# A change to a kernel

A Trainium2 kernel in raw Bass. Each change is traced through the code before it is run; then its result is given, and at the end why.

## The inputs

From the reference program:

~~~python
D_MODEL = 1024
BATCH = 1
SEQ = 256
DEPTH = 2
GRID_W = 64
Q_BLOCK = 128
HEAD_DIM = 64
ROPE_THETA = 10000.0
EPS = 1e-6
NEG_INF = -1e30
A_HEADS = 8
A_KV_HEADS = 2
B_HEADS = 8
B_BRANCHES = ((128, 1), (512, 4), (2048, 16))
NUM_BUCKETS = 32
REL_MAX_DISTANCE = 1024
C_HEADS = 16
C_Q_RANK = 256
C_KV_RANK = 128
C_NOPE_DIM = 64
C_ROPE_DIM = 32
C_V_DIM = 64
D_FF = 4 * D_MODEL
A_Q_W = A_HEADS * HEAD_DIM
A_KV_W = A_KV_HEADS * HEAD_DIM
B_W = B_HEADS * HEAD_DIM
AB_IN_W = A_Q_W + 2 * A_KV_W + 3 * B_W
AB_OUT_IN = A_Q_W + B_W
C_DOWN_W = C_Q_RANK + C_KV_RANK + C_ROPE_DIM
C_QK_DIM = C_NOPE_DIM + C_ROPE_DIM
C_OUT_IN = C_HEADS * C_V_DIM
N_EVEN = (DEPTH + 1) // 2
N_ODD = DEPTH // 2
N_EVEN_2 = (DEPTH + 1) // 2
N_ODD_2 = DEPTH // 2
MIX_WIDTH = D_MODEL
HALF = MIX_WIDTH // 2
ML_HEADS = 4
ML_HD = HALF // ML_HEADS
ML_CHUNK = 64
FOX_HEADS = 8
FOX_HD = HALF // FOX_HEADS
FOX_QBLOCK = 128
SSM_HEADDIM = 64
SSM_HEADS = HALF // SSM_HEADDIM
SSM_GROUPS = 2
SSM_CONV = 4
def setup_inputs(seed=0):
    out = dict(first_inputs(seed))
    for name, value in second_inputs(seed + 1).items():
        if name != "x":
            out[name + "_2"] = value
    return out
def setup_inputs(seed=0):
    import zlib
    import numpy as np
    out = dict(_drawn_inputs(seed))
    spreads = {}
    factors = {'norm_mix_g': 7.033,
     'a_q_norm_g': 8.0,
     'a_k_norm_g': 8.0,
     'c_q_norm_g': 8.0,
     'c_kv_norm_g': 8.0,
     'ev_ml_norm_2': 8.0,
     'od_conv_b_2': 8.0,
     'od_d_skip_2': 8.0,
     'od_ssm_norm_2': 8.0,
     'od_pool_b_2': 8.0,
     'od_pool_scale_2': 3.003,
     'ffn_conv_b_2': 6.512}
    for name, (base, spread) in spreads.items():
        noise = np.random.default_rng([zlib.crc32(name.encode()), seed]).standard_normal(out[name].shape)
        drawn = base * np.exp(spread * noise) if base else spread * noise
        out[name] = __import__('jax').numpy.asarray(drawn.astype(out[name].dtype))
    for name, factor in factors.items():
        out[name] = (out[name] * factor).astype(out[name].dtype)
    return out
~~~

## The kernel

This version passes the check below. Parts that the changes do not touch are left out, as marked.

~~~python
import math
from contextlib import ExitStack
import numpy as np
import concourse.bass as bass
import concourse.mybir as mybir
F32 = mybir.dt.float32
F32R = mybir.dt.float32r
ACT = mybir.ActivationFunctionType
ALU = mybir.AluOpType
AX = mybir.AxisListType
P = 128
T = 256
TT = T // P
# ... lines 14 to 19 left out
RMS_EPS, LN_EPS = 1e-6, 1e-5
ALPHA = 4.0 ** 0.25
RAW, CUT = 3, 4
AHEAD = 3
CW = 2048
# ... lines 25 to 31 stand in the diff
START, _n = {}, 0
for _name, _k in STREAM:
    START[_name] = _n
    _n += _k
CHUNKS = _n
PARTS = [("mix_g", 16), ("mlp_g", 16), ("final_g", 8), ("aq_g", 1), ("aq_gs", 1), ("ak_g", 1), ("ak_gs", 1),
# ... lines 38 to 45 left out
NPAR = _n
# ... lines 47 to 53 left out
def build(nc, x, stream, params, consts, onehot, logc, relb, evb_row, ln_rows, pool_w, pool_mat, vec_row, vec_scratch, out):
    with ExitStack() as ctx:
# ... lines 56 to 58 left out
        def S(name):
            if name not in sems:
                sems[name] = ctx.enter_context(nc.semaphore(name))
            return sems[name]
        bank = [ctx.enter_context(nc.psum_tensor(f"bank{b}", [P, 512], F32)) for b in range(8)]
        raw = sb("raw", [P, RAW, CW])
        w_hi = sb("w_hi", [P, CUT, 8, 256], F32R)
        w_lo = sb("w_lo", [P, CUT, 8, 256], F32R)
        xs = sb("xs", [P, DT, 2, T], F32R)
        xs_hi, xs_lo = xs[:, :, 0, :], xs[:, :, 1, :]
        h = sb("h", [P, DT, T])
        par = sb("par", [P, NPAR])
# ... lines 71 to 75 left out
        tb = sb("tb", [P, 2, 512])
# ... lines 77 to 92 left out
        sq = carve(2048, "p (k t) -> p k t", t=T)
        yb = carve(2048, "p (k t) -> p k t", t=T)
        prob = carve(1024, "p (b n) -> p b n", b=2)
        probT = carve(1024, "p (b n) -> p b n", b=2)
        prob3 = [prob[:, 0, :], prob[:, 1, :], tb[:, 0, :]]
        prob4 = [prob[:, 0, :], prob[:, 1, :], tb[:, 0, :], tb[:, 1, :]]
        r_q, eps_col = small[:, 24:40], small[:, 16:18]
        mixer = used[0]
        qa = carve(1536, "p (k t) -> p k t", t=T)
        qb = carve(2048, "p (k t) -> p k t", t=T)
# ... lines 103 to 109 stand in the diff
        vc = carve(2048, "p (s n) -> p s n", s=TT)
        used[0] = mixer
        ef = carve(5120, "p (k t) -> p k t", t=T)
        ve = carve(2048, "p (s n) -> p s n", s=TT)
        evb = yb.rearrange("p k t -> p (k t)")[:, 0:1024]
# ... lines 115 to 138 left out
        r_bc, eps_s, r_col = rstd[:, :], mu[:, :], small[:, 60:62]
# ... lines 140 to 152 left out
        def pc(name, i=0, rows=P):
            return par[0:rows, COL[name] + i:COL[name] + i + 1]
        def cc(name, n, rows=P):
            return con[0:rows, CC[name]:CC[name] + n]
        eye, ones = cc("eye", 128), cc("ones", 128)
        def over(ap, n, where=1):
            if where == 1:
                return ap.unsqueeze(1).to_broadcast([ap.shape[0], n, ap.shape[1]])
            return ap.unsqueeze(2).to_broadcast([ap.shape[0], ap.shape[1], n])
# ... lines 162 to 170 left out
        fills = [0] * 8
# ... lines 172 to 174 left out
        made = {}
        def claim(pe, key):
            while turn[0] % 8 >= rotating[0]:
                turn[0] += 1
            b = turn[0] % 8
            turn[0] += 1
            return claim_bank(pe, key, b)
        def claim_bank(pe, key, b):
            if fills[b]:
                pe.wait_ge(S(f"bank{b}_drained"), fills[b])
# ... lines 185 to 188 left out
        def filled(ins, key):
            b = made[key][0]
            fcount[b] += 1
            ins.then_inc(S(f"bank{b}_filled"), 1)
            made[key][2:] = [f"bank{b}_filled", fcount[b]]
        def filled_by_chunk(key, c):
            made[key][2:] = ["chunk_used", c + 1]
        def full(eng, key):
            b, _, s, n = made[key]
            eng.wait_ge(S(s), n)
            return bank[b]
        def drained(ins, key):
            return ins.then_inc(S(f"bank{made[key][0]}_drained"), 1)
# ... lines 202 to 207 stand in the diff
            mm = nc.tensor.matmul
            def chunk(c):
                pe.wait_ge(S("w_lo_ready"), c + 1)
                return w_hi[:, c % CUT], w_lo[:, c % CUT]
            def used_up(ins):
                ins.then_inc(S("chunk_used"), 1)
            def three(out, lh, ll, rh, rl, start, stop):
                mm(out, lh, rh, start=start, stop=False, skip_group_check=True)
                mm(out, lh, rl, start=False, stop=False, skip_group_check=True)
                return mm(out, ll, rh, start=False, stop=stop, skip_group_check=True)
            def dense(name, rows, first=0, tiles=2, wait=None, pairs=False, tiles_in=tuple(range(8)), between=lambda i: None,
                      after=lambda i: None, src=(xs_hi, xs_lo)):
                for i in range(first, rows):
                    c = START[name] + i
                    hi, lo = chunk(c)
                    o = claim(pe, (name, i))
                    nt = tiles if i == rows - 1 else 2
                    stepwise = i == 0 and wait is not None
                    order = [(j, k) for k in tiles_in for j in range(nt)] if stepwise else \
                        [(j, k) for j in range(nt) for k in range(8)]
                    for j, k in order:
                        if not stepwise and (j, k) == (1, 0):
                            between(i)
                        if stepwise and pairs and j == 0 and k % 2 == 0:
                            pe.wait_ge(S("xs_ready"), XS[wait] - 3 + tiles_in.index(k) // 2)
                        if stepwise and not pairs and j == 0:
                            pe.wait_ge(S("xs_ready"), XS[wait] - 7 + tiles_in.index(k))
                        s = slice(j * P, (j + 1) * P)
                        last = three(o[:, j * T:(j + 1) * T], hi[:, k, s], lo[:, k, s], src[0][:, k, :],
                                     src[1][:, k, :], start=(k == tiles_in[0] and not j) if stepwise else k == 0, stop=(k == 7))
                    used_up(last)
                    filled_by_chunk((name, i), c)
                    after(i)
            def dense_beside(name, rows, first=0, wait=None, tiles_in=tuple(range(8))):
                for i in range(first, rows):
                    c = START[name] + i
                    hi, lo = chunk(c)
                    o = [claim(pe, (name, i)), claim(pe, (name, i, "second"))]
                    stepwise = i == 0 and wait is not None
                    order = [(j, k) for k in tiles_in for j in range(2)] if stepwise else [(j, k) for j in range(2) for k in range(8)]
                    for j, k in order:
                        if stepwise and j == 0 and k % 2 == 0:
                            pe.wait_ge(S("xs_ready"), XS[wait] - 3 + tiles_in.index(k) // 2)
                        s = slice(j * P, (j + 1) * P)
                        mm(o[j][:, :], hi[:, k, s], xs[:, k, :, :].rearrange("p a t -> p (a t)"), start=(k == tiles_in[0]), stop=False,
                           skip_group_check=True)
# ... lines 254 to 259 left out
            def half_piece(name, part, j, src):
                c = START[name] + 2 * part + j // 4
                hi, lo = half_views(c)
                key = (name, part, j // 2)
# ... lines 264 to 275 left out
            def last_half(name, i, src, wait, sums=lambda: None):
                c = START[name] + 2
                hi, lo = half_views(c)
# ... lines 279 to 287 left out
                hi, lo = half_views(c + 1)
# ... lines 289 to 314 left out
            def down_by_tokens(name, kt, ready, i):
                chunks, o = 2 * kt // 4, {}
                for c in range(chunks):
                    hi, lo = half_views(START[name] + c)
                    steps = [(u, t) for u in range(4) for t in range(TT)] if c < chunks - 1 else \
                        [(u, t) for t in range(TT) for u in range(4)]
                    for u, t in steps:
                        n, k = divmod(4 * c + u, kt)
                        key = (name, 2 * n + t)
# ... lines 324 to 334 left out
            def token_major(name, blocks, wait):
                for n in range(blocks):
                    o = [claim(pe, (name, n, t)) for t in range(TT)]
                    for kb in range(2):
                        c = START[name] + 2 * n + kb
                        hi, lo = chunk(c)
                        hi = hi.rearrange("p a b -> p (a b)").rearrange("p (k n) -> p k n", k=4)
                        lo = lo.rearrange("p a b -> p (a b)").rearrange("p (k n) -> p k n", k=4)
# ... lines 343 to 350 left out
            def down(name, kt, ready, per, after):
                for c in range(kt * 4 // 8):
                    hi, lo = chunk(START[name] + c)
                    for u in range(8 * c, 8 * c + 8):
                        n, k = divmod(u, kt)
                        if n == 0 and k % per == 0:
                            pe.wait_ge(S("hidden_ready"), ready + k // per + 1)
# ... lines 358 to 369 left out
            def token_sums(i):
                o = claim(pe, ("ssq", i))
                pe.wait_ge(S("squares_summed"), i + 1)
                for j in range(2):
                    last = mm(o[:, 0:T], ones, squares[:, j * T:(j + 1) * T], start=(j == 0), stop=(j == 1))
                if i in (0, 2, 4):
                    for t in range(TT):
                        for j in range(2):
                            last = mm(o[:, T + t:T + t + 1], squares[:, j * T + t * P:j * T + (t + 1) * P], ones[:, 0:1],
                                      start=(j == 0), stop=(j == 1))
                filled(last, ("ssq", i))
            def project(name, wait):
                dense(name, 4, wait=wait, src=(xo_hi, xo_lo))
# ... lines 383 to 425 stand in the diff
                o = claim(pe, ("vb", n)) if t == 0 else bank[made[("vb", n)][0]]
                s = slice(t * P, (t + 1) * P)
                for k in range(8):
                    last = three(o[:, t * T:(t + 1) * T], xs_hi[:, k, s], xs_lo[:, k, s], hi[:, k, :], lo[:, k, :],
                                 start=(k == 0), stop=(k == 7))
# ... lines 431 to 437 stand in the diff
            def b_tile(n, j):
                c = START["b_qk"] + n if n < 3 else START["b_qk3"]
                hi, lo = chunk(c)
                o = claim(pe, ("b_qk", n)) if j == 0 else bank[made[("b_qk", n)][0]]
                s = slice(j * P, (j + 1) * P)
                for k in range(8):
                    last = three(o[:, j * T:(j + 1) * T], hi[:, k, s], lo[:, k, s], xs_hi[:, k, :], xs_lo[:, k, :],
# ... lines 445 to 448 left out
            def first_half(name, m, wait):
                c = START[name] + m // 2
                hi, lo = (x.rearrange("p a b -> p (a b)").rearrange("p (j k n) -> p j k n", j=4, k=4) for x in chunk(c))
                if m == 0:
                    pe.wait_ge(S("xs_ready"), XS[wait] - 4)
# ... lines 454 to 464 left out
            def second_half(name, k, wait, tiles):
                c = START[name] + 2 + (k - 4) // 2
                hi, lo = (x.rearrange("p a b -> p (a b)").rearrange("p (k j n) -> p k j n", k=2, j=8) for x in chunk(c))
                pe.wait_ge(S("xs_ready"), XS[wait] - 7 + k)
# ... lines 469 to 481 left out
            def pair_scores(name, p, q, k, gate=None):
                o = [claim(pe, (name, "S", 2 * p + e)) for e in range(2)]
                last = [None, None]
                for t in range(TT):
                    for e in range(2):
                        i = 2 * p + e
                        last[e] = mm(o[e][:, t * T:(t + 1) * T], q(i)[:, t * P:(t + 1) * P], k(i), start=gate is None or t == 0,
                                     stop=gate is None, skip_group_check=gate is not None)
                if gate:
                    for t in range(TT):
                        for e in range(2):
                            row, rows = gate(2 * p + e)
                            last[e] = mm(o[e][:, t * T:(t + 1) * T], row, rows, start=False, stop=(t == 1), skip_group_check=True)
                for e in range(2):
                    filled(last[e], (name, "S", 2 * p + e))
# ... lines 497 to 505 left out
            def pair_values(name, p, base, v, probT=probT):
                for e in range(2):
                    evacuated(pe, (name, "T", 2 * p + e))
                o = claim(pe, (name, "O", p))
                for s in range(TT):
                    for e in range(2):
                        last = mm(o[64 * e:64 * e + 64, 0:T], v(2 * p + e, s), probT[:, e, s * T:(s + 1) * T],
                                  start=(s == 0), stop=(s == 1))
                last.then_inc(S("pair_pv"), 1)
                made[(name, "O", p)][2:] = ["pair_pv", base // 2 + p + 1]
            def ab_step(p):
                if p < 4:
                    pe.wait_ge(S("qa_ready"), p // 2 + 1)
                    pe.wait_ge(S("ka_ready"), 1)
# ... lines 520 to 526 stand in the diff
                    b_tile(0, 0)
                elif p < 4:
                    b_tile(p - 1, 1)
                elif p == 4:
                    v_tile(1, 1)
# ... lines 532 to 549 left out
                elif p == 8:
                    second_half("ab_out", 6, "ab", range(4))
                if p == 1:
                    evacuated(pe, "va")
                elif p in (5, 7):
                    evacuated(pe, ("vb", (p - 5) // 2))
# ... lines 556 to 562 stand in the diff
                    second_half("ab_out", 7, "ab", range(8))
            for p in range(9):
                ab_step(p)
            def opened(name, wait, banks, sums):
                for i in range(4):
# ... lines 568 to 570 left out
                    hi, lo = (x.rearrange("p a b -> p (a b)").rearrange("p (k j n) -> p k j n", k=2, j=8) for x in chunk(c))
                    pe.wait_ge(S("xs_ready"), XS[wait] - 3 + i)
# ... lines 573 to 588 left out
            dense("c_down", 3, tiles=1, wait="n2", pairs=True, between=lambda c: token_sums(2) if c == 1 else None)
# ... lines 590 to 599 left out
            def uq(n):
                c = START[f"c_uq{n // 4}"]
                hi, lo = (x.rearrange("p a b -> p (a b)").rearrange("p (k n) -> p k n", k=2) for x in chunk(c))
# ... lines 603 to 613 left out
            def kn(n):
                hi, lo = (x.rearrange("p a b -> p (a b)") for x in chunk(START["c_ukv"]))
# ... lines 616 to 621 left out
            def c_values(n):
                c = START["c_ukv"]
                hi, lo = (x.rearrange("p a b -> p (a b)") for x in chunk(c))
# ... lines 625 to 894 left out
        def _(act):
            af = nc.scalar.activation
            chain = [0]
            def link(ins):
                chain[0] += 1
                ins.then_inc(S("act_chain"), 1)
                act.wait_ge(S("act_chain"), chain[0])
            def cut(c):
                if c >= CHUNKS:
                    return
                act.wait_ge(S(f"raw{c % RAW}"), 16 * (c // RAW + 1))
                if c >= CUT:
                    act.wait_ge(S("chunk_used"), c - CUT + 1)
                af(w_hi[:, c % CUT].rearrange("p a b -> p (a b)"), raw[:, c % RAW, :], ACT.Copy)\
                    .then_inc(S("w_hi_ready"), 1)
# ... lines 910 to 918 left out
            def high_pair(n, src, g):
                for j in range(2):
                    ins = af(xs_hi[:, 2 * n + j, :], src[:, j * T:(j + 1) * T], ACT.Copy,
                             scale=pc(g[0], g[1] + 2 * n + j))
                ins.then_inc(S("xs_hi"), 1)
            def square_pair(n, src):
                af(sums[:, :] if n == 0 else squares, src, ACT.Square).then_inc(S("pair_squared"), 1)
# ... lines 926 to 965 left out
            def norm(i):
                g, b, p0 = ln_par(i)
                for t in range(TT):
# ... lines 969 to 974 left out
                    if i == 8:
                        key = last_piece(i, 0, t)
                        drained(af(token_half(0, t), by_tile(bank[made[key][0]][:, :]), ACT.Identity, **factor), key)
                        continue
                    key = last_piece(i, 1, t)
                    o = bank[made[key][0]]
                    for n in PAIRS if t == 0 else (0, 1):
                        src = token_pair(n, t) if n < 2 else by_tile(o[:, (n - 2) * T:(n - 1) * T])
# ... lines 983 to 987 left out
                def affine(n):
                    o = full(act, ("turn", i, n))
                    for j in range(2):
                        k = 2 * n + j
                        af(o[:, j * T:(j + 1) * T], o[:, j * T:(j + 1) * T], ACT.Identity, bias=pc(b, p0 + k),
                           scale=pc(g, p0 + k)).then_inc(S("affine_act"), 1)
# ... lines 994 to 1006 left out
            def mlp(name, opened=False):
                hb = HT[name]
                def high(i):
                    act.wait_ge(S("squared"), SQ[name] + i + 1)
                    af(hT_hi[:, 2 * i:2 * i + 2, :].rearrange("p a b -> p (a b)"), bank[made[(name, i)][0]][:, :],
                       ACT.Copy).then_inc(S("hidden_hi"), 1)
                for i in range(17):
                    if i >= 1:
                        high(i - 1)
                    if i < 16:
# ... lines 1017 to 1019 left out
                        if opened and i < 6:
# ... lines 1021 to 1023 left out
                            af(tb[:, i % 2, :], o[:, :], ACT.Relu).then_inc(S("relu"), 1)
                        else:
                            evacuated(act, (name, i, "second"))
                            af(o[:, :], tb[:, i % 2, :], ACT.Relu).then_inc(S("relu"), 1)
# ... lines 1028 to 1030 left out
            def gated(name, layer):
                def first(i):
# ... lines 1033 to 1035 left out
                    for j in range(2):
                        t = 22 * j + i
                        af(gate[i % 2][:, j * T:(j + 1) * T], tb[:, i % 2, j * T:(j + 1) * T], ACT.Identity,
                           bias=pc("fcb", 44 * layer + t), scale=pc("fcw", 132 * layer + 88 + t)).then_inc(S("tap2"), 1)
# ... lines 1040 to 1042 left out
                for i in range(23):
# ... lines 1044 to 1046 left out
                    if i >= 1:
# ... lines 1048 to 1050 left out
                        af(hT_hi[:, a, :], gate[a % 2][:, 0:T], ACT.Copy).then_inc(S("hidden_hi"), 1)
# ... lines 1052 to 1057 left out
                        load_rows(n)
            def chunks(name, n):
                for i in range(n):
                    cut(START[name] + i + AHEAD)
# ... lines 1062 to 1098 stand in the diff
            warm(ACT.Exp)
            act.wait_ge(S("vec_stored"), 16)
            for t in range(TT):
                for a in range(4):
                    src = bass.AP(vec_scratch.tensor, 255 - P * t - 32 * a, [[511, 32], [512 * 32, 8], [1, T]])
                    act.dma_start(biasB[32 * a:32 * a + 32, :, t, :], src).then_inc(S("bias_loaded"), 16)
            def v_copies(n):
# ... lines 1106 to 1108 left out
                drained(ins, ("vb", n))
# ... lines 1110 to 1114 left out
                    pair_exps("AB", p, 0, lambda i, t: r_q[:, 2 * i + t:2 * i + t + 1])
                elif p < 8:
                    pair_exps("AB", p, 0)
# ... lines 1118 to 1140 left out
            for n, g in enumerate([("cq_g", 0), ("ckv_g", 0)]):
# ... lines 1142 to 1144 left out
                ins.then_inc(S("xs_hi"), 1)
                act.wait_ge(S("xs_ready"), XS["cq"] - 1 + n)
                drained(af(c_sq[:, 2 * n:2 + n, :].rearrange("p a b -> p (a b)"), o[:, 0:(2 - n) * T], ACT.Square),
# ... lines 1148 to 1339 left out
        def _(dve):
            v = nc.vector
            chain = [0]
            def link(ins):
                chain[0] += 1
                ins.then_inc(S("dve_chain"), 1)
                dve.wait_ge(S("dve_chain"), chain[0])
            xh = [0]
            def rest(dst, src, hi):
                xh[0] += 1
                dve.wait_ge(S("xs_hi"), xh[0])
                return v.tensor_tensor(dst, src, hi.bitcast(F32), ALU.subtract)
            def low_pair(n, src, g):
                xh[0] += 1
                dve.wait_ge(S("xs_hi"), xh[0])
                for j in range(2):
                    k = 2 * n + j
                    ins = v.scalar_tensor_tensor(xs_lo[:, k, :], src[:, j * T:(j + 1) * T], pc(g[0], g[1] + k),
                                                 xs_hi[:, k, :].bitcast(F32), ALU.mult, ALU.subtract)
                ins.then_inc(S("xs_ready"), 1)
# ... lines 1360 to 1397 left out
            def norm(i, factor=None):
                def piece(n, t):
# ... lines 1400 to 1415 left out
                    at = 12 * t + 6 * n
# ... lines 1417 to 1451 left out
                key = last_piece(i, 1, 1)
# ... lines 1453 to 1483 left out
            def fold(name, i):
                for j, key in enumerate([(name, i), (name, i, "second")]):
                    o = full(dve, key)
                    ins = v.tensor_reduce(tb[:, i % 2, j * T:(j + 1) * T], o[:, :].rearrange("p (a t) -> p t a", a=2), AX.X, ALU.add)
                    if j or name in HT2:
                        drained(ins, key)
            def mlp(name, norm_of):
                hb = HT[name]
                def low(i):
# ... lines 1493 to 1498 left out
                    v.engine_nop().then_inc(S("hidden_ready"), 1)
                for i in range(17):
# ... lines 1501 to 1504 left out
                    if i < 16:
                        dve.wait_ge(S("relu"), SQ[name] + i + 1)
                        o = bank[made[(name, i)][0]]
                        v.tensor_tensor(o[:, :], tb[:, i % 2, :], o[:, :], ALU.mult).then_inc(S("squared"), 1)
                    if i == 2:
                        inverse_square(norm_of)
            def gated(name, layer):
                hb, tp = HT[name], TAP[name]
                for i in range(23):
# ... lines 1514 to 1527 left out
                    if i < 22:
# ... lines 1529 to 1531 left out
                        for tap in (1, 2):
                            for j in range(2):
                                ti = 22 * j + i
                                ins = v.scalar_tensor_tensor(t[:, j, tap:T], u[:, j, 0:T - tap],
                                                             pc("fcw", 132 * layer + 44 * (2 - tap) + ti),
                                                             t[:, j, tap:T], ALU.mult, ALU.add)
                                if (tap, j) == (2, 1):
                                    ins.then_inc(S("tapped"), 1)
                                else:
                                    link(ins)
            def hb2(name):
# ... lines 1543 to 1560 stand in the diff
            dve.wait_ge(S("rooted"), 1)
# ... lines 1562 to 1605 stand in the diff
                for i in (2 * p, 2 * p + 1):
                    b = base + i
                    o = full(dve, (name, "S", i))
                    nm = small[:, 2 * (b % 4):2 * (b % 4) + 2]
# ... lines 1610 to 1617 left out
            def pair_probs(name, p, base):
                for i in (2 * p, 2 * p + 1):
# ... lines 1620 to 1625 left out
                    v.tensor_tensor(pr, pr, over(rc, T, 2), ALU.mult).then_inc(S("prob_ready"), 1)
                    dve.wait_ge(S("prob_ready"), b + 1)
            def pair_low(name, p, dst, xs0):
                o = full(dve, (name, "O", p))
                drained(rest(dst[1][:, xs0 + p, :], o[:, 0:T], dst[0][:, xs0 + p, :]), (name, "O", p))
                evacuated(dve, (name, "O", p))
                v.engine_nop().then_inc(S("xs_ready"), 1)
# ... lines 1633 to 1980 left out
            for n in range(2):
                o = bank[made[("pool", n)][0]]
                xh[0] += 1
                dve.wait_ge(S("xs_hi"), xh[0])
# ... lines 1985 to 1988 left out
                v.engine_nop().then_inc(S("xs_ready"), 1)
# ... lines 1990 to 2009 left out
        def _(pool):
            def low(c, slot_r, slot_c):
                pool.wait_ge(S("w_hi_ready"), c + 1)
# ... lines 2013 to 2022 left out
            for c in range(CHUNKS // body * body, CHUNKS):
                low(c, c % RAW, c % CUT)
            evacuated(pool, last_piece(8, 0, 0))
            pool.wait_ge(S("ln_rows_loaded"), 16 * 4)
            first = token_half(0, 0)
            nc.gpsimd.tensor_tensor(first, first, ln_g[:, 0:4, :], ALU.mult).then_inc(S("first_gained"), 1)
            pool.wait_ge(S("first_gained"), 1)
# ... lines 2030 to 2039 stand in the diff
            sp.dma_start(prob.rearrange("p b n -> p (b n)")[0:8, 512:1024], logc).then_inc(S("const_loaded"), 16)
            sp.dma_start(tb[0:32, 0, 0:8], relb).then_inc(S("const_loaded"), 16)
            sp.dma_start(pw[:, :, :], pool_w).then_inc(S("const_loaded"), 16)
            body = RAW * CUT
            rounds = (CHUNKS - RAW) // body
            with nc.sync.Fori(0, rounds) as i:
                for j in range(body):
                    sp.wait_ge(S("w_lo_ready"), i * body + j + 1)
                    sp.dma_start(raw[:, j % RAW, :], stream[bass.ds(i * body + j + RAW, 1)].rearrange("a p n -> (a p) n"))\
                        .then_inc(S(f"raw{j % RAW}"), 16)
            for c in range(RAW + rounds * body, CHUNKS):
                sp.wait_ge(S("w_lo_ready"), c - RAW + 1)
                sp.dma_start(raw[:, c % RAW, :], stream[c]).then_inc(S(f"raw{c % RAW}"), 16)
            for n, t, done, count in ((1, 0, "result_dve", 1), (0, 0, "result_pool", 1), (1, 1, "result_dve", 2),
                                      (0, 1, "result_dve", 3)):
                sp.wait_ge(S(done), count)
                sp.dma_start(out[:, 4 * n:4 * n + 4, t * P:(t + 1) * P], token_half(n, t)).then_inc(S("stored"), 16)
            sp.wait_ge(S("stored"), 16 * 4)
# ... lines 2058 to 2107 left out
        full = np.where((q[:, None] <= q[None, :]) & (q[:, None] > q[None, :] - w), 1 / np.minimum(q + 1, w).astype(f)[None, :], 0)
        full = full - np.eye(T, dtype=f)
        mat[:, g, 0:T], mat[:, g, T:] = full[:P], full[P:, P:]
    return c, onehot, np.ascontiguousarray(np.broadcast_to(logc, (8, 512))), mat
def by_output(w):
    n = w.shape[1]
    return w.reshape(8, P, n // 256, 256).transpose(2, 1, 0, 3).reshape(-1, P, CW)
def by_unit(w):
    kt = w.shape[0] // P
    return w.reshape(kt, P, 4, 256).transpose(2, 0, 1, 3).reshape(-1, 8, P, 256).transpose(0, 2, 1, 3).reshape(-1, P, CW)
# ... lines 2118 to 2120 left out
def by_input_half(w):
    first = w[:512].reshape(4, P, 2, 4, P).transpose(2, 1, 3, 0, 4).reshape(2, P, CW)
    second = w[512:].reshape(2, 2, P, 8, P).transpose(0, 2, 1, 3, 4).reshape(2, P, CW)
    return np.concatenate([first, second])
def by_opened(w):
    return np.concatenate([w[:, :1024].reshape(4, 2, P, 8, P).transpose(0, 2, 1, 3, 4).reshape(4, P, CW), by_output(w[:, 1024:])])
# ... lines 2127 to 2131 left out
def padded(*parts, width):
    w = np.concatenate(parts, 1)
    return np.concatenate([w, np.zeros((w.shape[0], width - w.shape[1]), w.dtype)], 1)
def lay_out(i):
    ab = i["ab_w_in"][0]
    qa, ka, va, qb, kb, vb = np.split(ab, np.cumsum([512, 128, 128, 512, 512]), axis=1)
# ... lines 2138 to 2145 left out
    ukv = i["c_w_ukv"][0].reshape(128, 16, 128)
    ukv = np.concatenate([ukv[:, :, :64].reshape(128, 1024), ukv[:, :, 64:].reshape(128, 1024)], 1)[None]
    ev = i["ev_w_in_2"][0]
    cuts = np.cumsum([512, 512, 512, 512, 4, 4, 512, 512, 512])
    mq, mk, mv, mo, mi, mf, fq, fk, fv, ff = np.split(ev, cuts, axis=1)
    bq, bk, bv, bo, bi, bf, bfq, bfk, bfv, bff = np.split(i["ev_b_in_2"][0], cuts)
# ... lines 2152 to 2162 stand in the diff
        "gates": by_output(padded(padded(mf, ff, width=128), mi, width=256)),
        "ev_mv": by_block(mv), "ev_fv": by_block(fv), "ev_qk": by_output(np.concatenate([mq, mk], 1)),
        "ev_mo": by_output(mo), "ev_fqk": by_output(np.concatenate([x[:, P * n:P * n + P] for n in range(4) for x in (fq, fk)], 1)),
        "ev_out": by_half(i["ev_w_out_2"][0], 0), "fup0": by_output(up[0]), "fdown0": by_token_unit(i["ffn_w_down_2"][0]),
        "dt": by_output(padded(dt, width=256)), "od_xbc": by_output(xbc), "od_pool": by_block(pl), "od_z": by_output(z),
        "od_out": by_half(i["od_w_out_2"][0], 1), "fup1": by_output(up[1]), "fdown1": by_token_unit(i["ffn_w_down_2"][1]),
# ... lines 2169 to 2171 left out
    stream = np.concatenate([parts[name] for name, _ in STREAM])
    par = np.zeros((P, NPAR), np.float32)
# ... lines 2174 to 2226 left out
~~~

## The check

Each version is built for the chip and then run in the instruction-level simulator with its race detector on. The run must end, and the outputs must be finite and agree with the reference within bounds. A version can fail by a data race, a semaphore race, a deadlock, NaN or inf, wrong values, a read of memory that it has not written, or a refusal by the build. The simulator fills memory that was never written with NaN and refuses most reads of bytes that still belong to an earlier tile. The race detector takes semaphore waits and drains, with what follows from them, as order. Queue order serves between TensorE's matmuls and transposes, except in the row-tile case below; on another engine it does not order a compute instruction's write after an earlier compute instruction's read, whatever the distance. It also counts as data races, when nothing orders them, two engines on one PSUM bank and 32-partition quadrant, reads included; two matmuls from different row tiles of one tiling mode into one bank and quadrant; and two Pool instructions in which different Q7 cores both read or both write the same 16 partitions, the cores being counted from each operand's start partition. A wait on an engine's compute instruction covers its earlier compute instructions. Most reads of SBUF or PSUM bytes last written under another tensor's name are refused, padding included.

## Change 1, to the kernel above

~~~diff
--- before.py
+++ after.py
@@ -25,7 +25,7 @@
 PIECES = 4
 PAIRS = (0, 2, 1, 3)
 TILES = (0, 1, 4, 5, 2, 3, 6, 7)
-STREAM = [("ab_k", 1), ("ab_q", 2), ("va", 1), ("vb", 1), ("b_qk", 3), ("vb1", 1), ("b_qk3", 1), ("ab_out", 4), ("up0", 16), ("down0", 16),
+STREAM = [("ab_kv", 1), ("ab_q", 2), ("vb", 1), ("b_qk", 3), ("vb1", 1), ("b_qk3", 1), ("ab_out", 4), ("up0", 16), ("down0", 16),
           ("c_down", 3), ("c_uq0", 1), ("c_ukv", 1), ("c_uq1", 1), ("c_out", 4), ("up1", 16), ("down1", 16),
           ("gates", 1), ("ev_mv", 2), ("ev_qk", 4), ("ev_mo", 2), ("ev_fv", 2), ("ev_fqk", 4), ("ev_out", 4), ("fup0", 22), ("fdown0", 11),
           ("dt", 1), ("od_xbc", 4), ("od_pool", 2), ("od_z", 2), ("od_out", 4), ("fup1", 22), ("fdown1", 11)]
@@ -103,7 +103,7 @@
         v0 = carve(1280, "p (s n) -> p s n", s=TT)
         biasB = carve(4096, "p (h t k) -> p h t k", h=8, t=TT)
         lg = carve(1024, "p (b n) -> p b n", b=2)
-        k_std = sq[:, 4:6, :]
+        raws = yb[:, 0:6, :]
         used[0] = mixer
         qc = carve(4096, "p (k t) -> p k t", t=T)
         kc = carve(4096, "p (k t) -> p k t", t=T)
@@ -202,6 +202,9 @@
         def evacuated(eng, key):
             b, n, _, _ = made[key]
             eng.wait_ge(S(f"bank{b}_drained"), n)
+        for n in range(4):
+            fills[3 + n] += 1
+            made[("x_gained", n)] = [3 + n, fills[3 + n], None, None]
         block = ctx.enter_context(nc.Block())
         @block.tensor
         def _(pe):
@@ -383,43 +386,59 @@
             def keep_gate_banks(name):
                 rotating[0] = 6
                 gate_free[name] = fills[6:8]
-            pe.wait_ge(S("base_loaded"), 32)
-            def sums_and_bias(c):
-                if c == 0:
-                    token_sums(0)
-                    pe.wait_ge(S("const_loaded"), 16 * 5)
-                    o = claim(pe, "relb")
-                    filled(mm(o[0:8, :], tb[0:32, 0, 0:8], probT.rearrange("p b n -> p (b n)")[0:32, 0:512],
-                              start=True, stop=True), "relb")
+            def high_products(c, key, first):
+                pe.wait_ge(S("w_hi_ready"), c + 1)
+                o = claim(pe, key)
+                if first:
+                    for src, ready in ((xs_hi, "xs_hi"), (xs_lo, "xs_ready")):
+                        for k in range(8):
+                            if k % 2 == 0:
+                                pe.wait_ge(S(ready), k // 2 + 1)
+                            for j in range(2):
+                                mm(o[:, j * T:(j + 1) * T], w_hi[:, c % CUT, k, j * P:(j + 1) * P], src[:, k, :],
+                                   start=(src is xs_hi and k == 0 and j == 0), stop=False, skip_group_check=True)
                 else:
-                    pe.wait_ge(S("ka_sq"), 1)
-                    o = claim(pe, "ka_ssq")
-                    filled(mm(o[:, :], cc("blk", 128), sq[:, 4:6, :].rearrange("p k t -> p (k t)"), start=True, stop=True), "ka_ssq")
-                    swapped(2)
+                    for j in range(2):
+                        for k in range(8):
+                            for src in (xs_hi, xs_lo):
+                                mm(o[:, j * T:(j + 1) * T], w_hi[:, c % CUT, k, j * P:(j + 1) * P], src[:, k, :],
+                                   start=(src is xs_hi and k == 0 and j == 0), stop=False, skip_group_check=True)
+            def low_products(c, key):
+                _, lo = chunk(c)
+                o = bank[made[key][0]]
+                for j in range(2):
+                    for k in range(8):
+                        last = mm(o[:, j * T:(j + 1) * T], lo[:, k, j * P:(j + 1) * P], xs_hi[:, k, :], start=False, stop=(k == 7),
+                                  skip_group_check=True)
+                used_up(last)
+                filled_by_chunk(key, c)
             def swapped(n):
                 o = claim(pe, ("qa_swap", n))
-                filled(mm(o[:, :], cc("perm", 128), qa[:, 2 * n:2 * n + 2, :].rearrange("p k t -> p (k t)"),
-                          start=True, stop=True), ("qa_swap", n))
-            dense("ab_k", 1, wait="n0", pairs=True)
-            dense("ab_q", 2, between=sums_and_bias)
-            hi, lo = chunk(START["va"])
+                if n == 2:
+                    filled(mm(o[:, 0:T], cc("perm", 128), raws[:, 4, :], start=True, stop=True), ("qa_swap", n))
+                else:
+                    filled(mm(o[:, :], cc("perm", 128), raws[:, 2 * n:2 * n + 2, :].rearrange("p k t -> p (k t)"),
+                              start=True, stop=True), ("qa_swap", n))
+            high_products(START["ab_kv"], ("ab_kv", 0), True)
+            low_products(START["ab_kv"], ("ab_kv", 0))
+            high_products(START["ab_q"], ("ab_q", 0), False)
+            pe.wait_ge(S("base_loaded"), 16)
+            token_sums(0)
+            pe.wait_ge(S("const_loaded"), 16 * 5)
+            o = claim(pe, "relb")
+            filled(mm(o[0:8, :], tb[0:32, 0, 0:8], probT.rearrange("p b n -> p (b n)")[0:32, 0:512], start=True, stop=True), "relb")
+            low_products(START["ab_q"], ("ab_q", 0))
+            high_products(START["ab_q"] + 1, ("ab_q", 1), False)
+            pe.wait_ge(S("ka_copied"), 1)
+            pe.wait_ge(S("ka_sq"), 1)
+            o = claim(pe, "ka_ssq")
+            filled(mm(o[:, 0:T], cc("blk", 128), sq[:, 4, :], start=True, stop=True), "ka_ssq")
+            swapped(2)
             o = claim(pe, "va")
             for t in range(TT):
-                for k in range(8):
-                    s = slice(t * P, (t + 1) * P)
-                    last = three(o[:, t * P:(t + 1) * P], xs_hi[:, k, s], xs_lo[:, k, s], hi[:, k, 0:P], lo[:, k, 0:P],
-                                 start=(k == 0), stop=(k == 7))
-            used_up(last)
-            filled_by_chunk("va", START["va"])
-            pe.wait_ge(S("qa_sq"), 1)
-            swapped(0)
-            swapped(1)
-            o = claim(pe, "qa_sums")
-            for t in range(TT):
-                for n in range(4):
-                    last = mm(o[:, 4 * n + t:4 * n + t + 3:2], sq[:, n, t * P:(t + 1) * P], cc("blk", 128)[:, 0:128:64],
-                              start=True, stop=True)
-            filled(last, "qa_sums")
+                last = nc.tensor.transpose(o[:, t * P:(t + 1) * P], raws[:, 5, t * P:(t + 1) * P], eye)
+            filled(last, "va")
+            low_products(START["ab_q"] + 1, ("ab_q", 1))
             def v_tile(n, t):
                 c = START[("vb", "vb1")[n]]
                 hi, lo = chunk(c)
@@ -431,7 +450,18 @@
                 if t == 1:
                     used_up(last)
                     filled_by_chunk(("vb", n), c)
+            pe.wait_ge(S("qa_copied"), 1)
+            swapped(0)
             v_tile(0, 0)
+            pe.wait_ge(S("qa_copied"), 2)
+            swapped(1)
+            pe.wait_ge(S("qa_sq"), 2)
+            o = claim(pe, "qa_sums")
+            for t in range(TT):
+                for n in range(4):
+                    last = mm(o[:, 4 * n + t:4 * n + t + 3:2], sq[:, n, t * P:(t + 1) * P], cc("blk", 128)[:, 0:128:64],
+                              start=True, stop=True)
+            filled(last, "qa_sums")
             v_tile(0, 1)
             def half(ap, i):
                 return ap[64 * (i % 2):64 * (i % 2) + 64]
@@ -520,7 +550,7 @@
                 elif p < 8:
                     evacuated(pe, ("b_qk", p - 4))
                 if p < 4:
-                    pair_scores("AB", p, lambda i: half(qa, i)[:, i // 2, :], lambda i: half(qa, i)[:, 4 + i // 4, :])
+                    pair_scores("AB", p, lambda i: half(qa, i)[:, i // 2, :], lambda i: half(qa, i)[:, 4, :])
                 elif p < 8:
                     pair_scores("AB", p, lambda i: half(qb, i)[:, i // 2 - 4, :], lambda i: half(qb, i)[:, i // 2, :])
                 if p == 0:
@@ -556,7 +586,7 @@
                 if p == 8:
                     turn[0] += 4
                 if p >= 1:
-                    pair_values("AB", p - 1, 0, (lambda i, s: v0[:, s, 64 * (i // 4):64 * (i // 4) + 64]) if p <= 4 else
+                    pair_values("AB", p - 1, 0, (lambda i, s: v0[:, s, 64 * (i % 2):64 * (i % 2) + 64]) if p <= 4 else
                                 (lambda i, s: v0[:, s, 64 * i - 384:64 * i - 320]))
                 if p == 8:
                     second_half("ab_out", 6, "ab", range(4, 8))
@@ -1062,37 +1092,40 @@
             def pair_of_h(n):
                 return h[:, 2 * n:2 * n + 2, :].rearrange("p a b -> p (a b)")
             cut(0)
-            act.wait_ge(S("x_loaded"), 16)
-            act.wait_ge(S("base_loaded"), 32)
+            act.wait_ge(S("par_loaded"), 16)
             for n in range(4):
+                act.wait_ge(S("x_loaded"), 16 * (n // 2 + 1))
                 high_pair(n, pair_of_h(n), ("mix_g", 0))
+            square_pair(0, pair_of_h(0))
+            square_pair(1, pair_of_h(1))
             cut(1)
-            for n in range(4):
-                if n >= 2:
-                    act.wait_ge(S("squares_free"), n - 1)
-                square_pair(n, pair_of_h(n))
+            act.wait_ge(S("squares_free"), 1)
+            square_pair(2, pair_of_h(2))
             cut(2)
+            act.wait_ge(S("squares_free"), 2)
+            square_pair(3, pair_of_h(3))
             warm(ACT.Sqrt)
             act.wait_ge(S("const_loaded"), 16 * 5)
-            for n, (table, g) in enumerate([("cosA", "aq_g"), ("sinA", "aq_gs"), ("cosA", "ak_g"), ("sinA", "ak_gs")]):
-                ins = af(lg[:, n // 2, n % 2 * T:(n % 2 + 1) * T], cc(table, T), ACT.Copy, scale=pc(g))
+            for n, (table, g) in enumerate([("cosA", "ak_g"), ("sinA", "ak_gs"), ("cosA", "aq_g"), ("sinA", "aq_gs")]):
+                at = (n + 2) % 4
+                ins = af(lg[:, at // 2, at % 2 * T:(at % 2 + 1) * T], cc(table, T), ACT.Copy, scale=pc(g))
             ins.then_inc(S("tables"), 1)
-            cut(START["ab_k"] + AHEAD)
             act.wait_ge(S("ka_copied"), 1)
-            af(sq[:, 4:6, :], qa[:, 4:6, :], ACT.Square).then_inc(S("ka_sq"), 1)
+            af(sq[:, 4, :], raws[:, 4, :], ACT.Square).then_inc(S("ka_sq"), 1)
             root_of_sums(0)
-            cut(START["ab_q"] + AHEAD)
+            cut(START["ab_kv"] + AHEAD)
             evacuated(act, "relb")
             act.dma_start(vec_row, prob.rearrange("p b n -> p (b n)")[0:8, 0:512]).then_inc(S("row_stored"), 16)
-            cut(START["ab_q"] + 1 + AHEAD)
             act.wait_ge(S("ka_mean"), 1)
             o = bank[made["ka_ssq"][0]]
-            drained(af(k_std.rearrange("p a b -> p (a b)"), o[:, :], ACT.Sqrt), "ka_ssq")
-            act.wait_ge(S("qa_copied"), 1)
-            af(sq[:, 0:4, :], qa[:, 0:4, :], ACT.Square).then_inc(S("qa_sq"), 1)
+            af(o[:, 0:T], o[:, 0:T], ACT.Sqrt).then_inc(S("k_rooted"), 1)
+            cut(START["ab_q"] + AHEAD)
+            for n in range(2):
+                act.wait_ge(S("qa_copied"), n + 1)
+                af(sq[:, 2 * n:2 * n + 2, :], raws[:, 2 * n:2 * n + 2, :], ACT.Square).then_inc(S("qa_sq"), 1)
+            cut(START["ab_q"] + 1 + AHEAD)
             act.wait_ge(S("row_stored"), 16)
             act.dma_start(vec_scratch, vec_row.unsqueeze(1).to_broadcast([8, 32, 512])).then_inc(S("vec_stored"), 16)
-            chunks("va", 1)
             cut(START["vb"] + AHEAD)
             act.wait_ge(S("r_mean"), 1)
             af(r_q, r_q, ACT.Sqrt, scale=64.0).then_inc(S("r_rooted"), 1)
@@ -1543,18 +1576,30 @@
                 return HT2[name]
             dve.wait_ge(S("base_loaded"), 32)
             link(v.memset(small[:, :], 0.0))
+            dve.wait_ge(S("par_loaded"), 16)
             for n in range(4):
-                low_pair(n, h[:, 2 * n:2 * n + 2, :].rearrange("p a b -> p (a b)"), ("mix_g", 0))
+                dve.wait_ge(S("x_loaded"), 16 * (n // 2 + 1))
+                o = bank[made[("x_gained", n)][0]]
+                for j in range(2):
+                    ins = v.tensor_scalar(o[:, j * T:(j + 1) * T], h[:, 2 * n + j, :], pc("mix_g", 2 * n + j), None, ALU.mult)
+                ins.then_inc(S("x_scaled"), 1)
+                dve.wait_ge(S("x_scaled"), n + 1)
+                rest(xs_lo[:, 2 * n:2 * n + 2, :], o[:, :].rearrange("p (a b) -> p a b", a=2),
+                     xs_hi[:, 2 * n:2 * n + 2, :]).then_inc(S("xs_ready"), 1)
+                dve.wait_ge(S("xs_ready"), n + 1)
+                drained(v.engine_nop(), ("x_gained", n))
             for n in range(1, 4):
                 add_squares(0, n)
                 if n < 3:
                     v.engine_nop().then_inc(S("squares_free"), 1)
             def pair_of(n, ap=qa):
                 return ap[:, 2 * n:2 * n + 2, :]
-            o = full(dve, ("ab_k", 0))
-            drained(v.tensor_copy(pair_of(2).rearrange("p a b -> p (a b)"), o[:, :]), ("ab_k", 0))
-            evacuated(dve, ("ab_k", 0))
-            v.engine_nop().then_inc(S("ka_copied"), 1)
+            ka = qa[:, 4, :]
+            tabs = [lg[:, 0, 0:T], lg[:, 0, T:2 * T], lg[:, 1, 0:T], lg[:, 1, T:2 * T]]
+            o = full(dve, ("ab_kv", 0))
+            v.tensor_copy(raws[:, 4:6, :].rearrange("p a b -> p (a b)"), o[:, :]).then_inc(S("ka_copied"), 1)
+            dve.wait_ge(S("tables"), 1)
+            drained(v.tensor_tensor(ka, o[:, 0:T], tabs[2], ALU.mult), ("ab_kv", 0))
             o = full(dve, "relb")
             drained(v.tensor_tensor(prob.rearrange("p b n -> p (b n)")[0:8, 0:512], o[0:8, :],
                                     prob.rearrange("p b n -> p (b n)")[0:8, 512:1024], ALU.add), "relb")
@@ -1562,44 +1607,44 @@
             o = full(dve, ("ssq", 0))
             link(v.tensor_scalar(eps_col, o[:, T:T + 2], RMS_EPS / D, RMS_EPS ** 2, ALU.mult, ALU.add))
             inverse_root(0)
-            o = full(dve, ("ab_q", 0))
-            drained(v.tensor_copy(pair_of(0).rearrange("p a b -> p (a b)"), o[:, :]), ("ab_q", 0))
-            tabs = [lg[:, 0, 0:T], lg[:, 0, T:2 * T], lg[:, 1, 0:T], lg[:, 1, T:2 * T]]
-            dve.wait_ge(S("tables"), 1)
-            def rope(n, c, s):
+            def cosine(n):
+                o = full(dve, ("ab_q", n))
+                v.tensor_copy(pair_of(n, raws).rearrange("p a b -> p (a b)"), o[:, :]).then_inc(S("qa_copied"), 1)
+                drained(v.tensor_tensor(pair_of(n), o[:, :].rearrange("p (a b) -> p a b", a=2), over(tabs[0], 2), ALU.mult), ("ab_q", n))
+            def sine(n):
                 o = full(dve, ("qa_swap", n))
                 o = o[:, :].rearrange("p (a b) -> p a b", a=2)
-                link(v.tensor_tensor(o, o, over(s, 2), ALU.mult))
-                link(v.tensor_tensor(pair_of(n), pair_of(n), over(c, 2), ALU.mult))
-                return drained(v.tensor_tensor(pair_of(n), pair_of(n), o, ALU.add), ("qa_swap", n))
+                link(v.tensor_tensor(o, o, over(tabs[1], 2), ALU.mult))
+                evacuated(dve, ("ab_q", n))
+                drained(v.tensor_tensor(pair_of(n), pair_of(n), o, ALU.add), ("qa_swap", n))
+                evacuated(dve, ("qa_swap", n))
+                v.engine_nop().then_inc(S("qa_ready"), 1)
+            cosine(0)
             o = full(dve, "ka_ssq")
-            o = o[:, :].rearrange("p (j t) -> p j t", j=2)
-            v.scalar_tensor_tensor(o, o, 1.0 / 64, over(eps_s, 2), ALU.mult, ALU.add).then_inc(S("ka_mean"), 1)
-            rope(2, tabs[2], tabs[3])
-            o = full(dve, ("ab_q", 1))
-            drained(v.tensor_copy(pair_of(1).rearrange("p a b -> p (a b)"), o[:, :]), ("ab_q", 1))
-            for i in range(2):
-                evacuated(dve, ("ab_q", i))
-            v.engine_nop().then_inc(S("qa_copied"), 1)
-            evacuated(dve, "ka_ssq")
-            link(v.reciprocal(k_std, k_std))
-            evacuated(dve, ("qa_swap", 2))
-            v.tensor_tensor(pair_of(2), pair_of(2), k_std, ALU.mult).then_inc(S("ka_ready"), 1)
+            v.scalar_tensor_tensor(o[:, 0:T], o[:, 0:T], 1.0 / 64, eps_s, ALU.mult, ALU.add).then_inc(S("ka_mean"), 1)
+            o = full(dve, ("qa_swap", 2))
+            link(v.tensor_tensor(o[:, 0:T], o[:, 0:T], tabs[3], ALU.mult))
+            evacuated(dve, ("ab_kv", 0))
+            drained(v.tensor_tensor(ka, ka, o[:, 0:T], ALU.add), ("qa_swap", 2))
             o = full(dve, "va")
             for t in range(TT):
                 ins = v.tensor_scalar(v0[:, t, 0:P], o[:, t * P:(t + 1) * P], r_col[:, t:t + 1], None, ALU.mult)
             drained(ins, "va")
-            rope(0, tabs[0], tabs[1])
-            evacuated(dve, ("qa_swap", 0))
-            v.engine_nop().then_inc(S("qa_ready"), 1)
+            o = bank[made["ka_ssq"][0]]
+            dve.wait_ge(S("k_rooted"), 1)
+            link(v.reciprocal(o[:, 0:T], o[:, 0:T]))
+            evacuated(dve, ("qa_swap", 2))
+            drained(v.tensor_tensor(ka, ka, o[:, 0:T], ALU.mult), "ka_ssq")
+            evacuated(dve, "ka_ssq")
+            v.engine_nop().then_inc(S("ka_ready"), 1)
+            cosine(1)
+            sine(0)
             o = full(dve, "qa_sums")
             drained(v.scalar_tensor_tensor(r_q.rearrange("p (i t) -> p i t", t=2), o[:, 0:16].rearrange("p (i t) -> p i t", t=2),
                                            1.0 / 64, over(eps_col, 8), ALU.mult, ALU.add), "qa_sums")
             evacuated(dve, "qa_sums")
             v.engine_nop().then_inc(S("r_mean"), 1)
-            rope(1, tabs[0], tabs[1])
-            evacuated(dve, ("qa_swap", 1))
-            v.engine_nop().then_inc(S("qa_ready"), 1)
+            sine(1)
             dve.wait_ge(S("r_rooted"), 1)
             link(v.reciprocal(r_q, r_q))
             def pair_maxima(name, p, base, bias, factor=None):
@@ -2030,10 +2075,12 @@
             nc.gpsimd.tensor_tensor(first, first, ln_b[:, 0:4, :], ALU.add).then_inc(S("result_pool"), 1)
         @block.sync
         def _(sp):
-            sp.dma_start(h[:, :, :], x).then_inc(S("x_loaded"), 16)
+            sp.dma_start(raw[:, 0, :], stream[0]).then_inc(S("raw0"), 16)
+            sp.dma_start(par[:, :], params).then_inc(S("par_loaded"), 16)
+            for n in range(2):
+                sp.dma_start(h[:, 4 * n:4 * n + 4, :], x[:, 4 * n:4 * n + 4, :]).then_inc(S("x_loaded"), 16)
             sp.dma_start(con[:, 0:256], consts[:, 0:256]).then_inc(S("base_loaded"), 16)
-            sp.dma_start(par[:, :], params).then_inc(S("base_loaded"), 16)
-            for c in range(RAW):
+            for c in range(1, RAW):
                 sp.dma_start(raw[:, c, :], stream[c]).then_inc(S(f"raw{c}"), 16)
             sp.dma_start(con[:, 256:NCON], consts[:, 256:NCON]).then_inc(S("const_loaded"), 16)
             sp.dma_start(probT.rearrange("p b n -> p (b n)")[0:32, 0:512], onehot).then_inc(S("const_loaded"), 16)
@@ -2152,11 +2199,13 @@
     od = i["od_w_in_2"][0]
     z, xbc, dt, pl = np.split(od, np.cumsum([512, 1024, 8]), axis=1)
     up = i["ffn_w_up_2"].reshape(2, 1024, 2, 22, P).transpose(0, 1, 3, 2, 4).reshape(2, 1024, 5632)
+    heads = np.arange(512).reshape(2, 4, 64).transpose(1, 0, 2).reshape(-1)
+    ab_out = np.concatenate([i["ab_w_out"][0][:512][heads], i["ab_w_out"][0][512:]])
     b_qk = by_output(np.concatenate([x[:, P * n:P * n + P] for n in range(4) for x in (qb, kb)], 1))
     parts = {
-        "ab_k": by_output(np.concatenate([ka[:, :64], ka[:, :64], ka[:, 64:], ka[:, 64:]], 1)), "ab_q": by_output(qa),
-        "b_qk": b_qk[:3], "b_qk3": b_qk[3:], "vb": by_output(vb)[:1], "vb1": by_output(vb)[1:], "va": by_output(padded(va, width=256)),
-        "ab_out": by_input_half(i["ab_w_out"][0]), "up0": by_opened(i["mlp_w1"][0]), "down0": by_unit(i["mlp_w2"][0]),
+        "ab_kv": by_output(np.concatenate([ka, va], 1)), "ab_q": by_output(qa[:, heads]),
+        "b_qk": b_qk[:3], "b_qk3": b_qk[3:], "vb": by_output(vb)[:1], "vb1": by_output(vb)[1:],
+        "ab_out": by_input_half(ab_out), "up0": by_opened(i["mlp_w1"][0]), "down0": by_unit(i["mlp_w2"][0]),
         "c_down": by_output(padded(cd[:, :384], kr, kr, kr, kr, *[kr[:, swap]] * 4, width=768)),
         "c_uq0": uq[0:1], "c_ukv": ukv, "c_uq1": uq[1:2], "c_out": by_input_half(i["c_w_out"][0]), "up1": by_opened(i["mlp_w1"][1]),
         "down1": by_unit(i["mlp_w2"][1]),
~~~

### Trace

Step 1. The diff, in order.
- STREAM: "ab_k" becomes "ab_kv" and "va" goes, so every later START drops by one.
- carve: `k_std` goes; `raws = yb[:, 0:6, :]` is a new view of yb.
- Before the block: `fills[3..6]` go up by one, with keys ("x_gained", 0..3) on banks 3 to 6.
- PE start: `high_products`, `low_products`, new `swapped`; V comes from a transpose of `raws[:, 5]`; the wait on base_loaded falls from 32 to 16.
- PE: `swapped(0)`, `swapped(1)` and qa_sums move around `v_tile(0, 0)`, with waits on qa_copied and qa_sq.
- PE heads: K index 4, V column 64 * (i % 2).
- ACT: waits on par_loaded and x_loaded; new square order, table order, k_rooted, and qa_sq in two parts.
- DVE: a new wait on par_loaded, x_gained through PSUM, `cosine` and `sine`, K's normalisation in its bank.
- SP: chunk 0 first, par on par_loaded, x in two halves, con[:, 0:256] on base_loaded.
- Host: `heads` permutes the q columns and ab_out rows; "ab_kv" packs ka and va.

Step 2. STREAM and its chunk counts. The first line now sums to 1+2+1+3+1+1+4+16+16 = 45, the second to 42, the third to 52, the fourth to 46: CHUNKS = 185. In SP, rounds = (185 - 3) // 12 = 15, which loads chunks 3 to 182, and the tail loads 183 and 184. Chunks 0, 1 and 2 come from the first DMA and `range(1, RAW)`. ACT cuts 0, 1, 2, then START["ab_kv"]+3 = 3, then 4 and 5, then vb's 3+3 = 6. No chunk is skipped, and the dictionary's "ab_kv" entry holds one chunk of 256 columns.

Step 3. Banks of x_gained. DVE writes bank 3+n, and `drained(v.engine_nop(), ("x_gained", n))` raises bank{3+n}_drained to 1 after `dve.wait_ge(S("xs_ready"), n + 1)`. A PE claim of bank 3 finds fills[3] = 1 and waits for drained 1. PE's first claims take banks from the rotation, and the first one on bank 3 waits for DVE. The order holds as long as DVE reaches these lines.

Step 4. Operands there. `tensor_scalar(o[...], h[:, 2n+j, :], pc(...))` writes fp32 to PSUM, 4-byte elements, legal for VectorE. `rest` then has one PSUM tensor and one SBUF tensor, within the limit of one PSUM tensor input that the Trainium skill's PSUM page sets. Its read follows `dve.wait_ge(S("x_scaled"), n + 1)`. Legal and ordered.

Step 5. SP's semaphores, counted by hand. x_loaded: two DMAs, 16 each, total 32. ACT and DVE wait for 16 * (n // 2 + 1), that is 16, 16, 32, 32. Could x_loaded = 16 be met by parts of both DMAs? The Trainium skill's DMA page warns that two DMAs in flight on one semaphore can fill each other's counts, so n = 0 could read h early. That is a possible semaphore race, worth keeping.
- par_loaded: one DMA, 16; ACT waits 16, DVE waits 16.
- const_loaded: con[:, 256:], onehot, logc, relb, pw: 80, matching 16 * 5.
- base_loaded: in the old code con[:, 0:256] gave 16 and par gave 16, total 32. In the new code only `sp.dma_start(con[:, 0:256], ...).then_inc(S("base_loaded"), 16)` is left: total 16.

Step 6. Who waits on base_loaded now? PE has `pe.wait_ge(S("base_loaded"), 16)`, which is met. ACT's `act.wait_ge(S("base_loaded"), 32)` was removed. DVE keeps, as an unchanged line, `dve.wait_ge(S("base_loaded"), 32)` just before `link(v.memset(small[:, :], 0.0))`. Is it met? The semaphore stops at 16. Could an omitted line add the other 16? The old waits of PE, ACT and DVE were all 32, exactly the two printed DMAs; a third increment would have let 32 be met by other combinations in code that passes the race detector. The omitted parts are untouched, and the SP block is printed from its start to the stores. So nothing supplies it.

Step 7. The consequence. DVE stops at its first printed wait. Its `rest(...).then_inc(S("xs_ready"), 1)` never runs. PE runs the xs_hi half of `high_products(..., True)`: those waits need only w_hi_ready 1 and xs_hi 1 to 4, which ACT gives after par_loaded and x_loaded. Then `pe.wait_ge(S("xs_ready"), 1)` holds forever. ACT writes four high pairs, squares pairs 0 and 1, cuts chunk 1, then stops at `act.wait_ge(S("squares_free"), 1)`, an increment that DVE gives after `add_squares(0, 1)`. Pool cuts its low parts of chunks 0 and 1 and stops for w_hi_ready 3. SP refills raw for those and stops too. All five engines are stuck.

Step 8. The remaining places, briefly.
- Is `raws` written before read? DVE copies [:, 4:6] and increments ka_copied; PE waits ka_copied 1 before `swapped(2)` and the transpose. `cosine(n)` copies 2n:2n+2 and increments qa_copied; PE and ACT wait n+1. Whether yb is also `squares` or `sums` is in left-out lines.
- K in the bank: ACT's Sqrt in place waits ka_mean; DVE waits k_rooted before the reciprocal; drained comes after the multiply. Ordered.
- `eye` is a con column: PE waits const_loaded 80 before the transpose, after base_loaded 16. Covered.
- Heads: permuted order 0, 4, 1, 5, 2, 6, 3, 7 puts a KV-0 head at even i and a KV-1 head at odd i. K rows 0 to 63 hold KV head 0, rows 64 to 127 head 1, and V uses 64 * (i % 2). ab_out's rows are permuted the same way. Consistent.
- Tables: n = 0, 1 (K) go to slots 2, 3 and n = 2, 3 (Q) to slots 0, 1, which matches tabs[2], tabs[3] for K.

Step 9. Weighing. The stall on base_loaded is certain on every schedule: 16 supplied, 32 demanded, at DVE's first instructions. The shared x_loaded semaphore of step 5 is the only competitor: ACT's wait for 16 with two DMAs in flight may be reported as a race before the run comes to rest. It is a possible fault, while the hang is certain. No operand found would make the build refuse. The forecast is a deadlock, with the semaphore race as the alternative.

Verdict before the run: it deadlocks (chance of passing: 2 in 100).

### Result

The version failed with a semaphore race.

~~~text
SemaphoreRace: Activation (I-8494) waits for semaphore $152 x_loaded >= 16, which can be met by SP (I-13000) (incremented it to 16) and also by SP (I-13001) (incremented it to 32): on hardware the wait may pass after either.
~~~

## Trying a fix

Step 5 found it: x_loaded >= 16 in Activation (I-8494) can be met around SP's I-13000 or I-13001. Each half of h needs its own semaphore, on ACT and DVE alike, which keeps the split. Step 6's wait for base_loaded 32 must become 16.

~~~diff
--- before.py
+++ after.py
@@ -1095,5 +1095,5 @@
             act.wait_ge(S("par_loaded"), 16)
             for n in range(4):
-                act.wait_ge(S("x_loaded"), 16 * (n // 2 + 1))
+                act.wait_ge(S(f"x_loaded{n // 2}"), 16)
                 high_pair(n, pair_of_h(n), ("mix_g", 0))
             square_pair(0, pair_of_h(0))
@@ -1575,9 +1575,9 @@
             def hb2(name):
                 return HT2[name]
-            dve.wait_ge(S("base_loaded"), 32)
+            dve.wait_ge(S("base_loaded"), 16)
             link(v.memset(small[:, :], 0.0))
             dve.wait_ge(S("par_loaded"), 16)
             for n in range(4):
-                dve.wait_ge(S("x_loaded"), 16 * (n // 2 + 1))
+                dve.wait_ge(S(f"x_loaded{n // 2}"), 16)
                 o = bank[made[("x_gained", n)][0]]
                 for j in range(2):
@@ -2079,5 +2079,5 @@
             sp.dma_start(par[:, :], params).then_inc(S("par_loaded"), 16)
             for n in range(2):
-                sp.dma_start(h[:, 4 * n:4 * n + 4, :], x[:, 4 * n:4 * n + 4, :]).then_inc(S("x_loaded"), 16)
+                sp.dma_start(h[:, 4 * n:4 * n + 4, :], x[:, 4 * n:4 * n + 4, :]).then_inc(S(f"x_loaded{n}"), 16)
             sp.dma_start(con[:, 0:256], consts[:, 0:256]).then_inc(S("base_loaded"), 16)
             for c in range(1, RAW):
~~~

Each of x_loaded0 and x_loaded1 receives one DMA's 16, so a wait for 16 has only one source. base_loaded now reaches what DVE asks, and par has its own wait. One more semaphore is used. Left-out waits on the old names, or a clash of raws with other uses of yb, could still show a second fault; the printed waits reveal none, so a pass is more likely than not. Chance of passing: 75 in 100.

The patched version passed the check.

The pass confirms the two mends together, though the patched version was not run on a chip. Separate semaphores cure the race and keep the two loads of `h`. The try's "needs" is too strict: on the one semaphore, a first wait for 32, the total, would have been safe too, but pairs 0 and 1 would then wait for the second half of `h`. No run tested `dve.wait_ge(S("base_loaded"), 16)` alone, so its need rests on the count. That wait still holds DVE's start for `con[:, 0:256]`, which the memset and scaling printed after it do not read.

## Why change 1 failed

Between DMA increments such as these two, one that a wait did not count is safe only when ordered after that wait or after the increments it counted; the second load's is neither. The Trainium skill's DMA page gives the reason: up to 16 engines finish independently. A chip would be exposed too: ACT could scale parts of `h[:, 0:4, :]` that have not arrived. Before the change, one DMA loaded all of `h`, and 16 was the whole total.

The trace in hindsight. Step 5 had the right fact and quoted the rule. Step 9 misranked it: the race is "a possible fault, while the hang is certain." Wrong data is only possible, but two unordered increments that can both meet the wait for 16 are there on every schedule. ACT reaches that wait after `cut(0)` and par_loaded, neither of which needs DVE. A stall is found only once nothing can move, so the race comes first.

The second fault of steps 5 to 7 holds by count over the printed lines. Step 6's argument against a third increment in left-out lines is too strict: one ordered after the old waits, or after the increments of the two DMAs that they counted, would not have raced. The hang itself was not run, since the race ended the first check and the patch mended both at once.

Step 1 is loose as well: START falls by one only for the names after "va", and ab_q stays at 1.

To carry over. When one load is split into several DMAs on one semaphore, check each wait below the final total: another transfer in flight can meet it. When such a race and a hang stand together, ask whether the racing wait is reached without the stalled engine.
